# A change to a kernel

A Trainium2 kernel in Tile. Each change is traced through the code before it is run; then its result is given, and at the end why.

## The inputs

From the reference program:

~~~python
D_MODEL = 1024
BATCH = 1
SEQ = 1024
DEPTH = 2
PLE_DIM = 256
N_EVEN = (DEPTH + 1) // 2
N_ODD = DEPTH // 2
A_WIDTH = D_MODEL // 2
A_GROUPS = 4
A_GROUP_DIM = A_WIDTH // A_GROUPS
A_CHUNK = 128
B_HEADS = 4
B_HEAD_DIM = (D_MODEL // 2) // B_HEADS
B_WIDTH = B_HEADS * B_HEAD_DIM
B_CONV = 4
B_CHUNK = 64
C_HEADS = 8
C_HEAD_DIM = D_MODEL // (2 * C_HEADS)
C_VALUE_DIM = 2 * C_HEAD_DIM
Q_BLOCK = 128
D_FF = 4 * D_MODEL
EVEN_IN = 2 * A_WIDTH + 4 * B_WIDTH + 2 * B_HEADS
NORM_EPS = 1e-6
RES_SCALE = 0.5
kernel_name = 'hybrid_gmlp_gdn_diffattn_trunk'
_drawn_inputs = setup_inputs
def setup_inputs(seed: int = 0) -> dict:
    key = jax.random.key(seed)
    ks = jax.random.split(key, 32)
    f32 = jnp.float32
    def normal(k, shape, scale):
        return jax.random.normal(k, shape, f32) * scale
    def gain(k, shape):
        return 1.0 + 0.1 * jax.random.normal(k, shape, f32)
    dt = jnp.exp(jax.random.uniform(ks[9], (N_EVEN, B_HEADS), f32,
                                    minval=math.log(1e-3), maxval=math.log(1e-1)))
    return {
        'x': normal(ks[0], (BATCH, SEQ, D_MODEL), 1.0),
        'p': normal(ks[1], (DEPTH, BATCH, SEQ, PLE_DIM), 1.0),
        'ln_mix_e': gain(ks[2], (N_EVEN, D_MODEL)),
        'w_in_e': normal(ks[3], (N_EVEN, D_MODEL, EVEN_IN), D_MODEL ** -0.5),
        'gmlp_v_gain': gain(ks[4], (N_EVEN, A_WIDTH)),
        'gmlp_ws': normal(ks[5], (N_EVEN, A_GROUPS, A_CHUNK, A_CHUNK), A_CHUNK ** -0.5),
        'gmlp_bs': gain(ks[6], (N_EVEN, A_GROUPS, A_CHUNK)),
        'gdn_conv': normal(ks[7], (N_EVEN, B_CONV, 3 * B_WIDTH), B_CONV ** -0.5),
        'gdn_a_log': jnp.log(jax.random.uniform(ks[8], (N_EVEN, B_HEADS), f32, minval=1.0, maxval=16.0)),
        'gdn_dt_bias': dt + jnp.log(-jnp.expm1(-dt)),
        'gdn_out_gain': gain(ks[10], (N_EVEN, B_HEAD_DIM)),
        'w_out_e': normal(ks[11], (N_EVEN, A_WIDTH + B_WIDTH, D_MODEL), (A_WIDTH + B_WIDTH) ** -0.5 * RES_SCALE),
        'ln_mix_o': gain(ks[12], (N_ODD, D_MODEL)),
        'w_qkv_o': normal(ks[13], (N_ODD, D_MODEL, 3 * C_HEADS * C_VALUE_DIM), D_MODEL ** -0.5),
        'attn_q_gain': gain(ks[14], (N_ODD, C_HEAD_DIM)),
        'attn_k_gain': gain(ks[15], (N_ODD, C_HEAD_DIM)),
        'diff_lambda': normal(ks[16], (N_ODD, 4, C_HEAD_DIM), 0.1),
        'attn_sub_gain': gain(ks[17], (N_ODD, C_VALUE_DIM)),
        'w_out_o': normal(ks[18], (N_ODD, C_HEADS * C_VALUE_DIM, D_MODEL), (C_HEADS * C_VALUE_DIM) ** -0.5 * RES_SCALE),
        'ln_mlp': gain(ks[19], (DEPTH, D_MODEL)),
        'w_mlp1': normal(ks[20], (DEPTH, D_MODEL, D_FF), D_MODEL ** -0.5),
        'w_mlp2': normal(ks[21], (DEPTH, D_FF, D_MODEL), D_FF ** -0.5 * RES_SCALE),
        'ln_ple': gain(ks[22], (DEPTH, D_MODEL)),
        'w_ple_gate': normal(ks[23], (DEPTH, D_MODEL, D_MODEL), D_MODEL ** -0.5),
        'w_ple_proj': normal(ks[24], (DEPTH, PLE_DIM, D_MODEL), PLE_DIM ** -0.5 * RES_SCALE),
    }
def setup_inputs(seed=0):
    import zlib
    import numpy as np
    out = dict(_drawn_inputs(seed))
    spreads = {}
    factors = {'gmlp_v_gain': 3.496,
     'attn_q_gain': 3.067,
     'attn_k_gain': 3.262,
     'ln_ple': 5.002,
     'diff_lambda': 3.143}
    for name, (base, spread) in spreads.items():
        noise = np.random.default_rng([zlib.crc32(name.encode()), seed]).standard_normal(out[name].shape)
        drawn = base * np.exp(spread * noise) if base else spread * noise
        out[name] = __import__('jax').numpy.asarray(drawn.astype(out[name].dtype))
    for name, factor in factors.items():
        out[name] = (out[name] * factor).astype(out[name].dtype)
    return out
~~~

## The kernel

This version passes the check below. Parts that the changes do not touch are left out, as marked.

~~~python
import contextlib
import functools
import itertools
import math
from contextlib import ExitStack
import concourse.bass as bass
import concourse.tile as tile
from concourse import mybir
from concourse.masks import make_identity
F32 = mybir.dt.float32
F32R = mybir.dt.float32r
AF = mybir.ActivationFunctionType
# ... lines 13 to 38 left out
SYSTEMS = "k0 k1,k2 k3 d0,d1 s0,d2 s1 k4,d3 s2 k5,s3 k6 k7,d4 d5,d6 s4,d7 s5,s6,s7,,,,".split(",")
# ... lines 40 to 42 left out
class Ordered:
# ... lines 44 to 48 left out
        self.lag, self.last, self.before = lag, None, [None] * lag
# ... lines 50 to 52 left out
    def behind(self, inst, mark):
        self.tc.add_manual_dep(inst.ins, mark, mybir.DependencyInfo(mybir.DependencyClass.NoSync, mybir.DependencyReason.DATA), reason="order of issue")
    def _next(self, inst):
        self.mark = inst.ins.name
# ... lines 57 to 72 left out
        self.tiles = []
# ... lines 74 to 81 left out
        raw = self.T.raw(ks.stop - ks.start, self.m)
# ... lines 83 to 85 left out
    def at(self, k, cols=slice(None)):
# ... lines 87 to 103 left out
class Trunk:
    def __init__(self, tc, ctx):
# ... lines 106 to 109 left out
        self.hp = ctx.enter_context(tc.tile_pool(name="hs", bufs=1))
        ctx.enter_context(tc.tile_pool(name="gap", bufs=1)).tile([P, 8], F32, name="gap")
        self.tp = ctx.enter_context(tc.tile_pool(name="tmp", bufs=TB))
        self.sp = ctx.enter_context(tc.tile_pool(name="small", bufs=2))
        self.rp = ctx.enter_context(tc.tile_pool(name="region", bufs=1))
# ... lines 115 to 135 left out
    def slot(self, tag, shape, dt=F32, name="s"):
# ... lines 137 to 145 left out
        return self.wp.tile([P, n, m], F32, tag="raw", name=self.nm("raw"), bufs=RB)
    def parts(self, raw, lo_engine):
        hi, lo = (self.wp.tile(list(raw.shape), F32R, tag="w", name=self.nm("w"), bufs=WB) for _ in range(2))
        self.split(raw, hi, lo, lo_engine)
        self.low_mark = self.split_mark
# ... lines 151 to 241 left out
    def split(self, src, hi, lo, lo_engine=None):
        inst = self.nc.scalar.copy(hi, src)
        mark = self.casts.pop(0) if self.casts else None
        if mark:
            self.pe.behind(inst, mark)
# ... lines 247 to 250 left out
        self.split_mark = inst.ins.name
# ... lines 252 to 296 left out
    def mlp(self, x, x_tags, gain, w1, w2, gain_next, h_dram, p, last, side=iter(()), gates=iter(())):
# ... lines 298 to 307 left out
        def operands():
# ... lines 309 to 318 left out
            t1s = []
            def make_t4():
# ... lines 321 to 323 left out
                t1s.extend(tt(self.tmp(), x22[k], x11[k], ALU.subtract) for k in range(4))
                return t4
            def make_t1():
                b22.extend(self.split(x22[k], *self.hs_parts(1, 4 + k)) for k in range(4))
                return [self.split(t1s[k], *t) for k, t in enumerate(large((x_tags[0][1], x_tags[1][1])))]
# ... lines 329 to 340 left out
        def product(raws, b, ps=None):
# ... lines 342 to 344 left out
            for i in range(2):
                for k in range(4):
                    self.mm3(ps[i], [y[:, k % 2, i * P : (i + 1) * P] for y in a[k // 2]], b[k], new and k == 0, k == 3, not new)
                marks.append(self.pe.mark)
# ... lines 349 to 383 left out
        def fourth(c, s2):
            a12 = block(c, 0, 1)
            for i in range(2):
                tt(a12[i], a12[i], s2[i], ALU.subtract)
# ... lines 388 to 411 left out
        def rest(c):
            u, g11 = us.pop(c), g11s.pop(c)
            g12, g21, g22, v, g2 = work()
            s1, s2, s3, a22 = sums(c)
# ... lines 416 to 418 left out
            ps6 = product(s2, t2)
# ... lines 420 to 427 left out
            if not t1:
                t1.extend(make_t1())
            ps = product(s1, t1)
            plus(g22, v, ps)
            save(2, c, g22)
            product(fourth(c, s2), b22, ps)
# ... lines 434 to 444 left out
        def chained(c):
            u, g11, x = us.pop(c), g11s.pop(c), xs.pop(c)
            g12, g21, g22, v, g2 = work()
            s1, s2, s3, a22 = sums(c)
            product(s2, t2, x)
            for i in range(2):
                nc.scalar.copy(u[i], x[i])
            y = product(s1, t1)
# ... lines 453 to 466 left out
            product(fourth(c, s2), b22, y)
# ... lines 468 to 479 left out
        t4, t1, b22 = [], [], []
# ... lines 481 to 509 left out
        def left(n, kt):
# ... lines 511 to 520 left out
            if n == 3:
                s4 = load2(raw(), 0, 1, kt)
                tt(s4, s4, keep[0, kt], ALU.add)
                return tt(s4, s4, keep[1, kt], ALU.subtract)
# ... lines 525 to 528 left out
        def product2(n, ps, new=False, beside={}):
            for kt in range(NK):
# ... lines 531 to 545 left out
                marks.append(self.pe.mark)
        def add(m0, h, ps, done=lambda m, h: None):
# ... lines 548 to 569 left out
        if last:
# ... lines 571 to 574 left out
            self.mlp_mark = self.pe.mark
            add(0, 1, x, square)
        else:
            product2(2, y, True)
            add(0, 1, y, square)
            both = self.slot("B", [P, 2, HT], F32, "t1")
            t1 = [both[:, 0], both[:, 1], self.slot("d0", [P, HT], F32, "t1"), self.sp.tile([P, HT], F32, tag="rb1", name=self.nm("t1"), bufs=1)]
            def make_t1(k):
                nc.scalar.activation(t1[k], acc[k][0], AF.Copy, scale=gain_next[:, k : k + 1])
                nc.vector.scalar_tensor_tensor(t1[k], acc[k][1], gain_next[:, k : k + 1], t1[k], ALU.mult, ALU.subtract)
                self.hs_new[1][k] = self.split(t1[k], *self.hs_parts(1, k))
# ... lines 586 to 588 left out
            self.mlp_mark = self.pe.mark
            add(4, 1, x, put)
            self.t1 = t1
# ... lines 592 to 610 left out
        raw = self.tmp().rearrange("p (k m) -> p k m", k=2)
# ... lines 612 to 617 left out
    def ple(self, pT, acc, wpj, gain, gain_next, h_dram):
        nc = self.nc
        R = range(4)
        t1 = self.t1
        rings = itertools.cycle((("w", WB), ("raw", RB), ("w", WB), ("raw", RB), ("w", WB)))
        hs, rb, sqs = list(self.hs), list(self.rb), self.sqs[1]
        b11, b21, t1s, b22 = hs[0][0:4], hs[0][4:], hs[1][0:4], hs[1][4:]
# ... lines 625 to 637 left out
        def scaled(out, m, h, b, op):
            nc.vector.scalar_tensor_tensor(out, acc[m][h], gain[:, m : m + 1], b, ALU.mult, op)
            return out
        def right(half, k0, make):
            return [self.split(make(k), *self.hs_parts(half, k0 + k)) for k in R]
# ... lines 643 to 673 left out
        t2s = right(0, 0, lambda k: scaled(t1[k], 4 + k, 1, t1[k], ALU.subtract))
# ... lines 675 to 678 left out
        for q in R:
            nc.scalar.copy(w[q], product(q, a[5], t1s, bank(), True))
        a[7] = load(7)
        def make_t3(k):
            z = self.tmp()
            nc.scalar.activation(z, acc[k][1], AF.Copy, scale=gain[:, k : k + 1])
            return scaled(z, 4 + k, 1, z, ALU.subtract)
        t3s = right(0, 4, make_t3)
        t4s = right(1, 0, lambda k: scaled(t1[k], 4 + k, 0, t1[k], ALU.subtract))
# ... lines 688 to 712 left out
                put(m, 1)
        self.hs[1] = self.hs_new[1]
    def values(self, acc, gain, w_qkv):
        nc = self.nc
        r = self.r
        R = range(4)
        a11, a12, a22 = self.hs[0][0:4], self.hs[0][4:], self.hs[1][4:]
        v_dram = self.dp.tile([NT, P, D], F32, name="v_dram")
        def tt(a, b, op=ALU.add, out=None):
            out = a if out is None else out
            nc.vector.tensor_tensor(out, a, b, op)
            return out
        def raw(j, l, k):
            t = self.raw(1, HT)
            c0 = 2 * D + l * HT
            nc.sync.dma_start(t[:, 0], w_qkv[(4 * j + k) * P : (4 * j + k + 1) * P, c0 : c0 + HT])
            return t[:, 0]
        def ring():
            return self.wp.tile([P, 1, HT], F32R, tag="w", name=self.nm("w"), bufs=WB)[:, 0]
        def right(make):
            return [self.split(make(k), ring(), ring()) for k in R]
        def place(tag):
            if tag[0] == "A":
                t = self.slot(tag, [P, 4, HT], F32R, "s")
                return [t[:, k] for k in R]
            return [self.slot(f"c{k}", [P, HT], F32R, "s") for k in R]
        def left(tags, ts):
            his, los = (place(t) for t in tags)
            return [self.split(ts[k], his[k], los[k]) for k in R]
        def scaled(out, m, h, b, op, mark=None):
            inst = nc.vector.scalar_tensor_tensor(out, acc[m][h], gain[:, m : m + 1], b, ALU.mult, op)
            if mark:
                self.pe.behind(inst, mark)
            return out
        def banks():
            return [self.mm_ps() for _ in R]
        def product(ps, a, b, new=False):
            for k in R:
                for q in R:
                    self.mm3(ps[q], [y[:, q * P : (q + 1) * P] for y in a[k]], b[k], new and k == 0, k == 3, not new)
        def copies(tiles, ps, h):
            for q in R:
                nc.scalar.activation(tiles[q], ps[q], AF.Copy, scale=r[h][:, q : q + 1])
        def store(i, l, q, t):
            nc.sync.dma_start(v_dram[4 * i + q, :, l * HT : (l + 1) * HT], t)
        def close(i, l, ps, plus):
            for q in R:
                t = self.tmp()
                nc.vector.scalar_tensor_tensor(t, ps[q], r[i][:, q : q + 1], plus[q], ALU.mult, ALU.add)
                store(i, l, q, t)
        b21 = right(lambda k: raw(1, 0, k))
        t1 = [self.slot(f"c{8 + k}", [P, HT], F32, "t1") for k in R]
        t2 = [self.slot(f"c{4 + k}", [P, HT], F32, "t2") for k in R]
        for k in R:
            tt(raw(0, 1, k), raw(0, 0, k), ALU.subtract, t1[k])
        x, y = banks(), banks()
        u = [self.slot(t, [P, HT], F32, "u") for t in ("c12", "c13", "d0")]
        u.append(self.sp.tile([P, HT], F32, tag="rb0", name=self.nm("u"), bufs=1))
        product(y, a12, b21, True)
        copies(u, y, 0)
        b11 = right(lambda k: raw(0, 0, k))
        for k in R:
            inst = nc.vector.tensor_tensor(t2[k], t1[k], raw(1, 1, k), ALU.subtract)
            self.pe.behind(inst, self.ple_mark)
        product(x, a11, b11, True)
        close(0, 0, x, u)
        self.pe.floor = self.pe.mark
        r[1] = self.rms(1, self.sqs[1], rows=False, pt=y[0])[0]
        self.pe.floor = None
        t4s = right(lambda k: tt(raw(1, 0, k), t2[k]))
        for k in R:
            nc.scalar.activation(acc[k][1], acc[k][1], AF.Copy, scale=gain[:, k : k + 1])
            scaled(acc[4 + k][1], 4 + k, 1, acc[k][1], ALU.add, self.split_mark)
        s1, s3, s4 = ([acc[m + k][h] for k in R] for m, h in ((4, 1), (0, 1), (4, 0)))
        product(y, a22, t4s, True)
        s2 = [scaled(self.slot(f"c{k}", [P, HT], F32, "s2"), k, 0, s1[k], ALU.subtract) for k in R]
        s2s = left(("A4", "A5"), s2)
        t2s = right(lambda k: t2[k])
        mark = self.split_mark
        w = [self.sp.tile([P, HT], F32, tag=n, name=self.nm("w"), bufs=1) for n in ("rb1", "sqs0", "sqs1")]
# ... lines 793 to 805 stand in the diff
        def make_t3(k):
            b = raw(1, 1, k)
            self.pe.behind(nc.vector.tensor_tensor(b, b, raw(0, 1, k), ALU.subtract), mark)
            return b
        s3s = left(("A4", "A5"), s3)
        t3s = right(make_t3)
        product(x, s3s, t3s)
        close(1, 1, x, t)
        close(1, 0, x, w)
        s4s = left(("A3", "A2"), s4)
        b22 = right(lambda k: raw(1, 1, k))
        product(y, s4s, b22)
        close(0, 1, y, u)
        return v_dram
    def ple_out(self, pT, acc, gain, wg, wpj, out):
        nc = self.nc
        o = out.rearrange("(t p) f -> p t f", p=P)
        rh = self.sp.tile([P, NT], F32, tag="rh", name=self.nm("rh"))
        nc.vector.tensor_scalar(rh[:, 0:4], self.r[0], 0.5, None, ALU.mult)
        a11, a12, a22 = self.hs[0][0:4], self.hs[0][4:], self.hs[1][4:]
        R = range(4)
        def tt(out, a, b, op):
            nc.vector.tensor_tensor(out, a, b, op)
            return out
        def scaled(out, m, h, b, op):
            nc.vector.scalar_tensor_tensor(out, acc[m][h], gain[:, m : m + 1], b, ALU.mult, op)
            return out
        def raw(j, l, k):
            t = self.raw(1, HT)
            nc.sync.dma_start(t[:, 0], wg[(4 * j + k) * P : (4 * j + k + 1) * P, l * HT : (l + 1) * HT])
            return t[:, 0]
        def right(n, make):
            b = []
            for k in R:
                src = make(k)
                if n % 2:
                    hi, lo = (self.slot(f"c{2 * k + i}", [P, HT], F32R, "w") for i in range(2))
                else:
                    hi, lo = (self.wp.tile([P, 1, HT], F32R, tag="w", name=self.nm("w"), bufs=WB)[:, 0] for _ in range(2))
                b.append(self.split(src, hi, lo))
            return b
        def left(half, k0, make):
            return [self.split(make(k), *self.hs_parts(half, k0 + k)) for k in R]
        def weight_p(l):
            ws = []
            for k in range(2):
                t = self.raw(1, HT)
                nc.sync.dma_start(t[:, 0], wpj[k * P : (k + 1) * P, l * HT : (l + 1) * HT])
                if k:
                    hi, lo = (self.slot(f"c{12 + i}", [P, HT], F32R, "wp") for i in range(2))
                else:
                    both = self.slot("B", [P, 2, HT], F32R, "wp")
                    hi, lo = both[:, 0], both[:, 1]
                ws.append(self.split(t[:, 0], hi, lo))
            return ws
        def product(q, a, b, ps=None):
            new = ps is None
            ps = self.mm_ps() if new else ps
            for k in R:
                self.mm3(ps, [y[:, q * P : (q + 1) * P] for y in a[k]], b[k], new and k == 0, k == 3, not new)
            return ps
        def projected(i, q, wp, cols=slice(0, HT)):
            pp = self.aux_ps()
            for k in range(2):
                self.mm3(pp[:, cols], [x[:, q * P : (q + 1) * P] for x in pT[i][k]], [x[:, cols] for x in wp[k]], k == 0, k == 1)
            return pp
        def transposed(i, l, q):
            pt = self.aux([P, HT], "tr", "tr")
            for m in R:
                self.pe.transpose(pt[:, m * P : (m + 1) * P], acc[4 * l + m][i][:, q * P : (q + 1) * P], self.ident)
            return pt
        def others(i, l, q, wp):
            return projected(i, q, wp), transposed(i, l, q)
        def gate(i, q, ps, plus, cols=slice(0, HT)):
            y = self.tmp()
            if plus is not None:
                tt(y[:, cols], plus[:, cols], ps[:, cols], ALU.add)
                ps = y
            nc.scalar.activation(y[:, cols], ps[:, cols], AF.Tanh, scale=rh[:, 4 * i + q : 4 * i + q + 1])
            return y
# ... lines 886 to 891 left out
        b11 = right(0, lambda k: raw(0, 0, k))
        b21 = right(1, lambda k: raw(1, 0, k))
# ... lines 894 to 911 left out
        t4s = right(2, make_t4)
# ... lines 913 to 915 left out
        s1, s2 = ([self.hp.tile([P, HT], F32, tag=f"{n}1{k}", name=self.nm("s")) for k in R] for n in ("hi", "lo"))
        for k in R:
            z = self.tmp()
            nc.scalar.activation(z, acc[k][1], AF.Copy, scale=gain[:, k : k + 1])
            scaled(s1[k], 4 + k, 1, z, ALU.add)
            scaled(s2[k], k, 0, s1[k], ALU.subtract)
        s2s = left(0, 0, lambda k: s2[k])
        t2s = right(3, lambda k: t2[k])
# ... lines 924 to 931 left out
        def make_s3(k):
            z = self.tmp()
            nc.scalar.activation(z, acc[k][1], AF.Copy, scale=gain[:, k : k + 1])
            return scaled(z, k, 0, z, ALU.subtract)
        t3s = right(4, make_t3)
# ... lines 937 to 945 left out
        t1s = right(5, make_t1)
# ... lines 947 to 950 left out
        s4s = left(0, 4, lambda k: scaled(s2[k], 4 + k, 0, s2[k], ALU.add))
        b22 = right(6, lambda k: raw(1, 1, k))
        wp = weight_p(1)
        pss = []
        for q in R:
            pss.append(product(q, s1s, t1s))
# ... lines 957 to 963 left out
        self.pe.floor = self.pe.mark
# ... lines 965 to 971 left out
    def load_x(self, rows, half, gain, h_dram, first_gain=None):
# ... lines 973 to 991 left out
        if not half:
            early = [bank(0), bank(1)]
            for ts, n in ((range(2), WAIT[0]), (range(2, 4), WAIT[1])):
                for k in range(2):
                    turn(k, early[k], ts)
                self.pe.floor = self.pe.mark
                if first_gain:
                    first_gain()
                    self.pe.floor = self.pe.mark
                    first_gain = None
                self.idle(n)
                self.pe.floor = self.pe.mark
# ... lines 1004 to 1206 left out
                c0 = self.sp.tile([P, 4], F32, tag="c0", name=self.nm("c0"))
# ... lines 1208 to 1211 left out
                f = self.sp.tile([P, 4], F32, tag="of", name=self.nm("of"))
# ... lines 1213 to 1240 left out
        waiting = []
# ... lines 1242 to 1341 left out
    def mix_out(self, h, acc, w_out, h_dram, gain_next, k0=0, late=0):
# ... lines 1343 to 1386 left out
        if h == 0:
            if not k0:
                self.rb[0] = self.rms(0, self.sqs[0], far=True)[1]
            def norm(mark=None):
                lows = []
                for m in range(KT):
# ... lines 1393 to 1396 left out
                    elif mark:
                        self.pe.behind(inst, mark)
# ... lines 1399 to 1401 left out
            if k0:
                with self.tc.high_priority(EARLY):
                    r0 = self.rms(0, self.sqs[0], rows=False)[0]
                    self.ones_mark = self.pe.mark
                def rows_first():
                    self.pe.floor = self.pe.mark
                    self.rb[0] = self.row(0, r0)
                    self.rb_mark = self.pe.mark
# ... lines 1410 to 1418 left out
    def even_mix(self, first, rows_of_rest, rest_of_x, w_in, ws, bs, conv, a_log, dt_bias, v_gain, o_gain, masks, w_out, gain_next, h_dram):
# ... lines 1420 to 1749 left out
        def solve():
# ... lines 1751 to 1767 left out
            for j in range(1, 31):
# ... lines 1769 to 1772 left out
                if j % 3 == 1:
                    self.pe.behind(inst, self.pe.mark)
# ... lines 1775 to 1782 left out
        def merge():
# ... lines 1784 to 1793 left out
            for p in (1, 0):
# ... lines 1795 to 1803 left out
                last = self.pe.mark
# ... lines 1805 to 1813 left out
            for p in range(2):
# ... lines 1815 to 1818 left out
                last = self.pe.mark
# ... lines 1820 to 1832 left out
            last = self.pe.mark
            yield
            z = flat(d).rearrange("p (i n j) -> p i n j", i=2, j=64)
            for i in (1, 0):
# ... lines 1837 to 1839 left out
                last = self.pe.mark
# ... lines 1841 to 1975 left out
        def run(g, slot=True):
# ... lines 1977 to 1987 left out
        def chunk(st, front, n, parts=SLOTS):
            gens = dict(s=st, p=front)
            for what, units in zip(parts, share(n, len(parts))):
                for g in what:
                    run(gens[g], False)
                    self.pe.floor = self.pe.mark
# ... lines 1994 to 2146 left out
~~~

## The check

Each version is built for the chip and then run in the instruction-level simulator with its race detector on. The run must end, and the outputs must be finite and agree with the reference within bounds. A version can fail by a data race, a semaphore race, a deadlock, NaN or inf, wrong values, a read of memory that it has not written, or a refusal by the build. The simulator fills memory that was never written with NaN and refuses most reads of bytes that still belong to an earlier tile. Tile gives a tile its slot at its first write; tiles of one tag take their slots in the order in which the code first writes them, while other ready work may be reordered; a deadlock over slots is found when the kernel is built.

## Change 1, to the kernel above

~~~diff
--- before.py
+++ after.py
@@ -793,13 +793,14 @@
         w.append(self.slot("c4", [P, HT], F32, "w"))
         copies(w, y, 1)
         for k in R:
-            scaled(s4[k], 4 + k, 0, s2[k], ALU.add, mark)
-        for k in R:
             scaled(s3[k], k, 0, s3[k], ALU.subtract, mark)
         product(x, s2s, t2s)
         copies(u, x, 0)
+        t1s = right(lambda k: t1[k])
         s1s = left(("A0", "c"), s1)
-        t1s = right(lambda k: t1[k])
+        mark = self.split_mark
+        for k in R:
+            scaled(s4[k], 4 + k, 0, s2[k], ALU.add, mark)
         product(y, s1s, t1s, True)
         t = [self.slot(f"c{8 + k}", [P, HT], F32, "t") for k in R]
         copies(t, y, 1)
~~~

### Trace

1. The hunk, in order.
 - The `s4` loop, `scaled(s4[k], 4 + k, 0, s2[k], ALU.add, mark)`, leaves its place ahead of the `s3` loop. It reads and writes `acc[4+k][0]` and reads `s2[k]`.
 - `t1s = right(...)` moves ahead of `s1s = left(("A0", "c"), s1)`. It touches eight "w" ring tiles and reads `t1` in c8 to c11.
 - `mark = self.split_mark` is new, taken after the `s1s` splits.
 - The `s4` loop reappears after that, under the new mark. No PSUM bank, shape or hand-written semaphore changes.

2. `s3` loop. `scaled(s3[k], k, 0, s3[k], ALU.subtract, mark)` works in place: `acc[k][1] = acc[k][0]*gain - acc[k][1]`. It reads neither `s4` nor `s2`. Does `mark` still mean the `t2s` splits here? Yes: the reassignment stands below this loop. Closed.

3. `t1s` before `s1s`. The ring order of tag "w" was `t2s` (8 tiles), then `t1s` (8), then `t3s`. `left` takes A and c tags only, so no ring tile changes place. Any slot that `t1s` waits for belongs to an earlier ring tile. The latest of those are `t2s`, read by `product(x, s2s, t2s)`, whose inputs come from splits written above it. `t1` itself is freed after `t1s`, and `t` takes c8 to c11 later, as before. Closed: no added wait arises from this swap.

4. Values of the moved `s4`. Its inputs are `acc[4+k][0]`, `gain` and `s2[k]`. `s1[k]` is `acc[4+k][1]`, the other half, which `s1s` only reads. The first consumer of `s4` is `s4s = left(("A3", "A2"), s4)`, far below. The arithmetic would be unchanged, provided `s2[k]` still exists when it is read.

5. Where does `s2[k]` live? `s2 = [scaled(self.slot(f"c{k}", [P, HT], F32, "s2"), k, 0, s1[k], ALU.subtract) for k in R]`: tags c0 to c3. What does `left(("A0", "c"), s1)` write? For tag "c", `place` takes the last return, `[self.slot(f"c{k}", [P, HT], F32R, "s") for k in R]`: the same tags c0 to c3, for the low parts of `s1`. In the old order the last reader of `s2[k]` in the text was the `s4` loop, ahead of `s1s`. Now the new tiles of c0 to c3 come first in the text and the read of the old ones follows.

6. Does the later read see overwritten bytes? The region pool has `bufs=1`. Lines of `slot` are left out, but other reuse of c tags in this function treats each as one tile in turn. A tile's release depends on all of its accessors, so `s2[k]` is released only after `s4[k]` has read it. The low part of `s1[k]` gets its slot at its first write, and hence must wait for `s4[k]`. Wrong bytes are not read; the write waits instead.
 - k=0: low part of `s1[0]` into c0 waits for `s4[0]`.
 - k=1 and k=2: likewise c1 behind `s4[1]`, c2 behind `s4[2]`.
 - k=3: low part of `s1[3]` into c3 waits for `s4[3]`.

7. Could the scheduler simply issue the `s4` loop first, since other ready work may be reordered? Without a mark, it could: inputs are ready. But `scaled` does `self.pe.behind(inst, mark)`, and `behind` adds a NoSync dependency on the instruction named by `mark`. The new `mark` is `split_mark` after `left`, from the split of `s1[3]`. So all four `s4[k]` must be issued after it.

8. Which instruction of the split is it? `split` begins with `inst = self.nc.scalar.copy(hi, src)`; lines 247 to 250 are left out before `self.split_mark = inst.ins.name`. If it were the high copy into A0, `s4` could follow it and the low parts after that. The printed evidence favours the low part: `parts` says `self.low_mark = self.split_mark`, and the marks order vector instructions such as `scaled`. With the low part, the circle is: low part of `s1[3]` waits for c3, c3 waits for `s4[3]`, and `s4[3]` waits for the low part of `s1[3]`. For k=0, c0 waits for `s4[0]`, which also waits for the low part of `s1[3]`.

9. Remaining places. `product(y, s1s, t1s, True)` needs those low parts and would never finish; `t`, `close` and `s4s` follow it. No operand is illegal and no space grows.

10. Weighing. The circle over c3 is independent of timing, resting on the mark naming the low write. Slot release protects `s2`, so stale values or a foreign read rank lower. Forecast: scheduling finds no instruction able to go on, and the build reports a deadlock over the c slots.

Verdict before the run: it deadlocks (chance of passing: 5 in 100).

### Result

The version deadlocked.

~~~text
DeadlockException: Deadlock detected!
Tile ql_2804_13434 (needed by I-13436, InstMemset from kernel.py::1112) is waiting for a slot of tag 'c13' of pool 'region' (bufs=1); all of that tag's slots are held by u_2687_12781.
Tile ql_2805_13435 (needed by I-13437, InstMemset from kernel.py::1112) is waiting for a slot of tag 'd0' of pool 'region' (bufs=1); all of that tag's slots are held by u_2688_12782.
Tile raw_2787_13339 (needed by I-13340, InstDMACopy from kernel.py::728) is waiting for a slot of tag 'raw' of pool 'w' (bufs=8); all of that tag's slots are held by raw_2761_13221, raw_2762_13223, raw_2765_13230, raw_2766_13232, raw_2769_13239, raw_2770_13241, raw_2773_13248, raw_2774_13250.
Tile s_2751_13139 (needed by I-13144, InstTensorTensor from kernel.py::247) is waiting for a slot of tag 'c0' of pool 'region' (bufs=1); all of that tag's slots are held by s2_2724_13024.
Tile s_2752_13140 (needed by I-13146, InstTensorTensor from kernel.py::247) is waiting for a slot of tag 'c1' of pool 'region' (bufs=1); all of that tag's slots are held by s2_2725_13026.
Tile s_2753_13141 (needed by I-13148, InstTensorTensor from kernel.py::247) is waiting for a slot of tag 'c2' of pool 'region' (bufs=1); all of that tag's slots are held by s2_2726_13028.
Tile s_2754_13142 (needed by I-13150, InstTensorTensor from kernel.py::247) is waiting for a slot of tag 'c3' of pool 'region' (bufs=1); all of that tag's slots are held by s2_2727_13030.
If the tiles on a line above must be live at the same time, raise bufs= for their tag or give some of them another tag.
  line 2144, in kernel: with _tile.TileContext(nc, schedule_with_timeline_sim=True) as tc:
~~~

## Trying a fix

Steps 5 to 8 found it: s_2751 to s_2754, the low parts of `s1`, wait for c0 to c3, held by s2_2724 to s2_2727 until the marked `s4` loop reads them. The `s1` lows need another home; no new tile takes A2 here until `s4s`.

~~~diff
--- before.py
+++ after.py
@@ -798,5 +798,5 @@
         copies(u, x, 0)
         t1s = right(lambda k: t1[k])
-        s1s = left(("A0", "c"), s1)
+        s1s = left(("A0", "A2"), s1)
         mark = self.split_mark
         for k in R:
@@ -814,5 +814,5 @@
         close(1, 1, x, t)
         close(1, 0, x, w)
-        s4s = left(("A3", "A2"), s4)
+        s4s = left(("A3", "c"), s4)
         b22 = right(lambda k: raw(1, 1, k))
         product(y, s4s, b22)
~~~

The low parts of `s1` no longer need c0 to c3, so `s4` can follow their mark and then free `s2`. The low parts of `s4` take c0 to c3 afterwards, without a circle. A2 already receives a tile in this function; its former tile, which holds `s3`, must first be read by `s3s`. The new risk is a later, left-out user of c0 to c3, which now waits for the last product; a wait on earlier code closes no circle unless that code itself waits for later code. Chance of passing: 87 in 100.

The patched version passed the check.

The run confirms that the c0 to c3 circle is gone and no second fault shows; the patched version was not run on a chip. That A2's slot could be had rested partly on left-out lines, and the pass bears it out. The patch cures the fault for the check and keeps the whole change. It gives up the early release of c0 to c3, which the low parts of `s4` now hold until the last product, and it occupies A2 sooner.

## Why change 1 failed

The deciding rule combines the code and the message: a `bufs=1` slot is freed only after its tile's last reader, and that reader was ordered behind a write needing the same slot. Before the change, the `s4` loop stood ahead of `s1s` under the mark of the `t2s` splits, so `s2` could be read and freed before the low parts of `s1` claimed its slots.

On a chip. The build stops while the instructions are being ordered, so no program exists and nothing reaches a chip.

The trace in hindsight. Steps 5 to 8 hold and decided it: the shared tags, the last reader of `s2` and the place of the new mark.

Step 8 rested on left-out lines: whether `split_mark` names the high copy or the low write. The result supports the low write: the four waiting instructions are InstTensorTensor and no A0 slot is listed, and a mark on the high copy would not have closed the circle. Step 6's reading of the unseen `slot` lines is borne out by "pool 'region' (bufs=1)". Step 9's claim that `product(y, s1s, t1s, True)` would never finish also leans on the unseen `mm3`.

The trace did not mention that `make_t3` also takes the new `mark`. This is not the cause, and the patched version passes with it.

To carry over. When a read is moved or given a new ordering mark, check whether the marked instruction, or one that it waits for, first writes a tile that can get its slot only when the tile being read is released; if so, slot release and the manual order form a cycle. With `bufs=1`, any new tile of the same tag is such a tile.
